# A change to a kernel

A Trainium2 kernel in raw Bass. Each change is traced through the code before it is run; then its result is given, and at the end why.

## The inputs

From the reference program:

~~~python
D_MODEL = 1024
BATCH = 1
SEQ = 512
DEPTH = 1
EPS = 1e-6
POOL_WINDOWS = (2, 4, 8, 16)
POOL_GROUPS = 4
POOL_WIDTH = D_MODEL // 2
POOL_GROUP_DIM = POOL_WIDTH // POOL_GROUPS
DN_HEADS = 8
DN_HEAD_DIM = 128
DN_WIDTH = DN_HEADS * DN_HEAD_DIM
CONV_WIDTH = 4
CHUNK = 64
PEER_HEADS = 8
N_KEYS = 128
N_EXPERTS = N_KEYS * N_KEYS
PEER_TOPK = 16
PEER_HALF = 128
PEER_QUERY_DIM = 2 * PEER_HALF
PEER_BLOCK = 64
SPLIT_POINTS = (
    POOL_WIDTH,
    POOL_WIDTH + 3 * DN_WIDTH,
    POOL_WIDTH + 4 * DN_WIDTH,
    POOL_WIDTH + 4 * DN_WIDTH + DN_HEADS,
    POOL_WIDTH + 4 * DN_WIDTH + 2 * DN_HEADS,
    POOL_WIDTH + 4 * DN_WIDTH + 2 * DN_HEADS + D_MODEL,
)
IN_COLS = POOL_WIDTH + 4 * DN_WIDTH + 2 * DN_HEADS + 2 * D_MODEL
HEAD_DIM = 64
NSA_HEADS = 8
NSA_KV_HEADS = 2
SWA_HEADS = 8
SWA_KV_HEADS = 2
CMP_BLOCK = 32
CMP_STRIDE = 16
CMP_HIDDEN = 256
SLC_BLOCK = 64
N_SELECT = 16
NSA_WINDOW = 512
SWA_WINDOW = 128
Q_BLOCK = 128
RMS_EPS = 1e-6
NEG = -1e30
def setup_inputs(seed=0):
    out = dict(first_inputs(seed))
    for name, value in second_inputs(seed + 1).items():
        if name != "x":
            out[name + "_2"] = value
    return out
def setup_inputs(seed=0):
    import zlib
    import numpy as np
    out = dict(_drawn_inputs(seed))
    spreads = {}
    factors = {'b_ada_2': 4.03, 'g_post_2': 2.67, 'pe_cmp_k_2': 64.0, 'pe_cmp_v_2': 8.0}
    for name, (base, spread) in spreads.items():
        noise = np.random.default_rng([zlib.crc32(name.encode()), seed]).standard_normal(out[name].shape)
        drawn = base * np.exp(spread * noise) if base else spread * noise
        out[name] = __import__('jax').numpy.asarray(drawn.astype(out[name].dtype))
    for name, factor in factors.items():
        out[name] = (out[name] * factor).astype(out[name].dtype)
    return out
~~~

## The kernel

This version passes the check below. Parts that the changes do not touch are left out, as marked.

~~~python
import numpy as np
import concourse.bass as bass
from concourse import mybir
from contextlib import ExitStack
D = 1024
S = 512
P = 128
KT = D // P
TT = S // P
HEADS = 8
HD = 128
TOPK = 16
# ... lines 13 to 17 left out
ND = 384
# ... lines 19 to 22 left out
AHEAD = 32
# ... lines 24 to 28 left out
LEVELS = 7
# ... lines 30 to 53 left out
class Steps:
    def __init__(self, sem, first, names):
        self.sem, self.at = sem, {}
        for name in first:
            self.at[0, name] = len(self.at) + 1
        for rnd in range(HEADS // 2):
            for name in names:
                if name[0] != "+":
                    self.at[rnd, name] = len(self.at) + 1
                elif rnd < HEADS // 2 - 1:
                    self.at[rnd + 1, name[1:]] = len(self.at) + 1
    def done(self, rnd, name):
        return self.at[rnd, name]
def program(nc, x_in, stream, params_in, consts_in, keys_in, out):
# ... lines 68 to 77 left out
    with ExitStack() as ctx:
        def sb(name, cols, dt=f32):
            return ctx.enter_context(nc.sbuf_tensor(name, [P, cols], dt))
        def sem(name):
            return ctx.enter_context(nc.semaphore(name))
# ... lines 83 to 91 left out
        work = sb("work", 31600)
        ps = ctx.enter_context(nc.psum_tensor("ps", [P, 8, 512], f32))
        def const(name):
            a, w = CONST[name]
            return consts[:, a:a + w]
# ... lines 97 to 99 left out
        ident, ones, upper, iota = (const(n) for n in ("ident", "ones", "upper", "iota"))
        ADA_PART, ADA_BANK = (0, 32, 64), 4
        def view(base, at, *dims):
            n = int(np.prod(dims))
            assert at + n <= base.shape[1], (at, dims)
            v = base[:, at:at + n]
            if len(dims) == 1:
                return v
            names = "abcde"[:len(dims)]
            return v.rearrange(f"p ({' '.join(names)}) -> p {' '.join(names)}", **dict(zip(names, dims)))
        def over(ap, axis, n):
            v = ap.unsqueeze(axis)
            shape = list(v.shape)
            shape[axis] = n
            return v.broadcast_to(shape)
        XT = view(acts, 0, KT, S)
        XN = view(acts, KT * S, KT, S)
        class Region:
            def __init__(self, base, at=0):
                self.base, self.at = base, at
            def take(self, *dims):
                v = view(self.base, self.at, *dims)
# ... lines 122 to 134 left out
        r1 = Region(work)
# ... lines 136 to 138 left out
        pool_tmp = Region(work, SIDE - 2 * (16 + S)).take(2, 16 + S)
        RAW, CONV = r1.take(2, 3 + S), r1.take(2, S)
        class Slot:
            def __init__(self, region):
                t = region.take
                self.sq, self.ed, self.et, self.df = t(2, S), t(TT, HD), t(TT, HD), t(TT, HD)
                self.lk, self.t, self.tt, self.vb = t(TT, HD), t(TT, HD), t(TT, HD), t(TT, HD)
                self.kt, self.state, self.r, self.vn = t(TT, HD), t(HD), t(HD), t(HD)
# ... lines 147 to 156 stand in the diff
        QP = r2.take(4, S)
        PICK_AT = r2.at
        keys = r2.take(16, P)
        SC, SC2, CAND2 = r2.take(2, TT, P), r2.take(TT, P), r2.take(TT, 128)
        V1, I1 = r2.take(TT, 16, TOPK), r2.take(TT, 16, TOPK)
        BITS = r2.take(4, 512)
# ... lines 163 to 174 left out
        VE = view(acts, GE_AT + 2 * S, 2, S)
        I1T, I2T, GTT = TR.take(LD), TR.take(LD), TR.take(LD)
        def split_at(name, base, at, *dims):
            t = nc.alloc_sbuf_tensor_at(name, [P, int(np.prod(dims))], mybir.dt.float32r, offset=base + 4 * at)
            return view(t, 0, *dims)
        XH, XL = split_at("x_hi", work_at, 0, KT, S), split_at("x_lo", work_at, 4096, KT, S)
        DH, RING_LO = split_at("down_hi", work_at, 28672, 2, 1024), split_at("ring_lo", ring_at, 0, RING, 1024)
        r3 = Region(work, 8192)
# ... lines 183 to 188 left out
        UH, KEEP = split_at("up_hi", work_at, 8192, 4, 1024), view(work, 12288, (EXPERTS_A - KEPT) // 2, TU, 2, P)
        WH, WL = split_at("act_hi", work_at, 16384, 4, LD), split_at("act_lo", work_at, 16384 + 4 * LD, 4, LD)
        HD_IN = view(work, 18432, 2, GROUP // 2, TU, 2, P)
        GG = view(work, 26624, 2, CD, RING, BLOCK_T)
        ROW = view(work, 20480, ROWS, 1024)
        YTOK = (view(work, 25600, 1024), view(work, 6144, 1024))
        Y_BACK = view(work, 4096, TU, 1024)
# ... lines 196 to 198 left out
        SEL_L, TILE_L, TILE_Q = view(PF_FLAT, 0, 2, 2 * P), view(PF_FLAT, 4 * P, 2 * P), view(PF_FLAT, 6 * P, 2 * P).bitcast(u32)
        I1F_FLAT = I1F.rearrange("p c n j -> p (c n j)")
        LOOK_T, COL_L, COL_V, COL_W = view(I1F_FLAT, 0, 2 * P), *(view(I1F_FLAT, 2 * P + x, 1) for x in range(3))
# ... lines 202 to 211 left out
        r5 = Region(work)
# ... lines 213 to 215 left out
        SQ1 = view(work, 0, KT, S)
# ... lines 217 to 219 left out
        Q_TURNED = view(work, r5.at + KT * S + 2048, 2, S)
        X_HI2, W_HI2 = split_at("xn_hi_2", work_at, r5.at, KT, S), split_at("w_hi_2", work_at, r5.at + KT * S, 2, 1024)
        assert r5.at + KT * S + 3072 <= 31600
        r6 = Region(work, 16 * S)
        KK = r6.take(5, S)
        r6 = Region(work, 30 * S)
        XC, CB, HID = r6.take(2, 2, S), r6.take(2, 16, 62), r6.take(2, 2, 62)
        GT2 = view(work, 16 * S, 16, S)
# ... lines 228 to 254 left out
        V_STEPS = ["vb", "gu", "bkk", "diff", "l", "ltm", "tt", "t"]
        V_STEPS += ["at"]
        for l in range(1, LEVELS):
            T_STEPS += [f"x{l}"] + [f"tr{l - 1}"] * (l > 1) + [f"tx{l}"]
            A_STEPS += [f"x{l}"] + [f"tt{l - 1}"] * (l > 1)
            V_STEPS += [f"u{l}"]
        T_ENDS, A_ENDS = [[], []], [[], []]
        for c in range(TT):
            V_STEPS += [f"r{c}"] * (c > 0) + [f"s{c}"] * (c < TT - 1) + [f"o{c}"]
            for p in range(2):
                T_ENDS[p] += [f"pq{c}"] * (c > 0) + [f"v{c}", f"os{c}"] + ["+sumsq"] * (c == p + 1)
                A_ENDS[p] += [f"vn{c}"] + ["+sq"] * (c == p)
# ... lines 267 to 273 stand in the diff
            "sc_done", "sc_ready", "topk_done", "cand_ready"))
        cand_used, picked, ident_half = sem("cand_used"), sem("picked"), sem("ident_half_ready")
        gd_ready, ge_ready, gate_ready = sem("gd_ready"), sem("ge_ready"), sem("gate_ready")
        turned, turned_read = sem("turned"), sem("turned_read")
        onehot_a, onehot_b, gated_a = sem("onehot_a"), sem("onehot_b"), sem("gated_a")
        ada_rows, ada_turned = sem("ada_rows"), sem("ada_turned")
# ... lines 280 to 307 left out
        UNITS = [(kind, 2 * t + side) for t in range(4) for kind in ("cmp", "slc", "win") for side in range(2)] + [("swa", h) for h in range(8)]
# ... lines 309 to 355 left out
        def pair_side(v, level, side):
            return v.rearrange("p (a s n) -> p a s n", s=2, n=2 ** level)[:, :, side, :]
# ... lines 358 to 367 left out
        block = ctx.enter_context(nc.Block())
        @block.sync
        def _(sp):
            for q in range(4):
                sp.dma_start(view(acts, q * 2 * S, 2 * S), x_in[:, q * 2 * S:(q + 1) * 2 * S]).then_inc(x_part[q], 16)
# ... lines 373 to 503 left out
        @block.gpsimd
        def _(pool):
            g_ = nc.gpsimd
# ... lines 507 to 513 left out
            first = const("first").rearrange("p (g n) -> p g n", g=4)
            for g in range(4):
                pool.wait_ge(bank_free[g], 1)
                src = XA[:, g, :]
                for x in range(g + 1):
                    dst = pool_tmp[:, x % 2, :]
                    link(g_.tensor_tensor(dst[:, 16:], src[:, 16:], src[:, 16 - 2 ** x:16 + S - 2 ** x], ALU.add))
                    src = dst
                link(g_.tensor_tensor(RS16, src[:, 16:32], first[:, g, :], ALU.mult))
                link(g_.tensor_tensor(RS16, RS16, XA[:, g, 16:32], ALU.subtract))
                link(g_.tensor_scalar(src[:, 16:], src[:, 16:], 1.0 / 2 ** (g + 1), None, ALU.mult))
                link(g_.tensor_tensor(XA[:, g, 16:], src[:, 16:], XA[:, g, 16:], ALU.subtract))
                link(g_.tensor_copy(XA[:, g, 16:32], RS16))
            g_.memset(RS16, 0.0).then_inc(pool_ready, 1)
            def add_squares(sq, ready, before, done):
                for k in range(1, KT - 1):
                    pool.wait_ge(ready, before + k + 1)
                    last = g_.tensor_tensor(sq[:, k, :], sq[:, k, :], sq[:, k - 1, :], ALU.add)
# ... lines 532 to 535 left out
            for r in range(HEADS // 2):
                def each(fn, steps=1):
                    for p in range(2):
                        if own[p]:
                            pool.wait_ge(dG[p].sem, own[p])
                        fn(p, 2 * r + p, slots[p])
                        own[p] += steps
                def mask(p, h, s):
                    pool.wait_ge(dA[p].sem, dA[p].done(r, "sq"))
                    if r:
                        pool.wait_ge(dT[p].sem, dT[p].done(r - 1, "turn_o"))
                    g_.tensor_tensor(s.lk, over(const("strict"), 1, TT), over(beta[:, :, h], 2, P), ALU.mult)\
                        .then_inc(dG[p].sem, 1)
                def kdec(p, h, s):
# ... lines 550 to 564 stand in the diff
            for d in range(KT):
                pool.wait_ge(bank_free[d % 4], (60 + d) // 4 + 1)
                g_.tensor_tensor(XN[:, d, :], GT[:, d, :], GT[:, 8 + d, :], ALU.add).then_inc(merged, 1)
            add_squares(SQ1, norm_sq, SQ_FFN, norm_acc)
            for h in range(8):
                pool.wait_ge(topk_done, 2 * h + 2)
# ... lines 571 to 573 left out
                g_.tensor_tensor(CAND[:, :, 0:64].rearrange("p c (a b) -> p c a b", a=4),
                                 over(a[:, :, 0:4], 3, 16), over(b, 2, 4), ALU.add)
                g_.tensor_tensor(CAND[:, :, 64:112].rearrange("p c (a b) -> p c a b", a=12),
                                 over(a[:, :, 4:16], 3, 4), over(b[:, :, 0:4], 2, 12), ALU.add).then_inc(cand_ready, 1)
# ... lines 578 to 648 left out
            for d in range(KT):
                pool.wait_ge(bank_free[(121 + d) % 4], (121 + d) // 4 + 1)
                g_.tensor_tensor(XN[:, d, :], GT2[:, d, :], GT2[:, 8 + d, :], ALU.add).then_inc(merged, 1)
# ... lines 652 to 654 left out
            g_.tensor_tensor(XT[:, 1, :], XT[:, 1, :], ZZ[:, 1, :], ALU.add).then_inc(pool_out, 1)
            pool.wait_ge(dup_done, 64)
        @block.scalar
        def _(act):
# ... lines 659 to 680 left out
            def root(n, bank, eps):
                act.wait_ge(norm_sum, n)
                nc.scalar.activation(rtok, ps[:, bank, 0:TT], ACT.Sqrt, bias=eps).then_inc(rs_out, 1)
# ... lines 684 to 763 left out
            for r in range(HEADS // 2):
                def each(fn, steps=1):
                    for p in range(2):
                        if own[p]:
                            act.wait_ge(dA[p].sem, own[p])
                        fn(p, 2 * r + p, slots[p], 4 * p)
                        own[p] += steps
                def four(v):
                    return v.rearrange("p c t -> p (c t)")
                def sq(p, rnd):
                    h, s = 2 * rnd + p, slots[p]
                    if own[p]:
                        act.wait_ge(dA[p].sem, own[p])
                    nc.scalar.activation(s.sq[:, 0, :], QKV[:, h, :], ACT.Square)
                    nc.scalar.activation(s.sq[:, 1, :], QKV[:, 8 + h, :], ACT.Square).then_inc(dA[p].sem, 1)
                    own[p] += 1
                def root_qk(p, rnd):
                    act.wait_ge(dT[p].sem, dT[p].done(rnd, "sumsq"))
                    nc.scalar.activation(slots[p].rqk[:, rnd % 2, :], ps[:, 4 * p + 2, 0:8], ACT.Sqrt, bias=const("eps")[:, 0:1])\
                        .then_inc(dA[p].sem, 1)
                    own[p] += 1
                if r == 0:
                    for p in range(2):
                        sq(p, 0)
                    for p in range(2):
                        root_qk(p, 0)
                def ktok(p, h, s, b):
                    act.wait_ge(dT[p].sem, dT[p].done(r, "turn"))
                    nc.scalar.activation(four(s.kt), ps[:, b, :], ACT.Copy).then_inc(dA[p].sem, 1)
                def e(p, h, s, b):
                    act.wait_ge(dV[p].sem, dV[p].done(r, "diff"))
                    nc.scalar.activation(s.ed, s.ed, ACT.Exp, scale=-1.0)
                    nc.scalar.activation(s.et, s.et, ACT.Exp).then_inc(dA[p].sem, 1)
                    gl = ps[:, b, :].rearrange("p (c t) -> p c t", c=TT)[:, :, P - 1]
                    nc.scalar.activation(s.egl, gl, ACT.Exp)
                    nc.scalar.activation(s.edl, s.df[:, :, P - 1], ACT.Exp).then_inc(dA[p].sem, 1)
                def lts(p, h, s, b):
                    act.wait_ge(dV[p].sem, dV[p].done(r, "ltm"))
                    nc.scalar.activation(four(s.df), ps[:, b + 2, :], ACT.Copy).then_inc(dA[p].sem, 1)
                each(ktok)
                nc.scalar.activation(zero_exp[:, 6:7], eps_norm, ACT.Exp)
                if r:
                    z_high(r - 1)
                each(e, 2)
                each(lts)
# ... lines 809 to 818 stand in the diff
                def osq(c):
                    for p, s in enumerate(slots):
                        act.wait_ge(dV[p].sem, dV[p].done(r, f"o{c}"))
                        nc.scalar.activation(s.ed[:, c, :], s.t[:, c, :], ACT.Square, accum_out=s.oss[:, c:c + 1])
                more = r < HEADS // 2 - 1
                for c in range(TT):
                    def vn(p, h, s, b):
                        act.wait_ge(dT[p].sem, dT[p].done(r, f"v{c}"))
                        nc.scalar.activation(s.vn, ps[:, b + 1, 0:P], ACT.Copy).then_inc(dA[p].sem, 1)
                    each(vn)
                    if c < 2 and more:
                        sq(c, r + 1)
# ... lines 831 to 838 left out
                def oroot(p, h, s, b):
                    act.wait_ge(dV[p].sem, dV[p].done(r, f"o{TT - 1}"))
                    link(nc.scalar.activation(s.ed[:, TT - 1, :], s.t[:, TT - 1, :], ACT.Square,
                                              accum_out=s.oss[:, TT - 1:TT]))
                    nc.scalar.activation(s.ors, s.oss, ACT.Sqrt, scale=1.0 / HD, bias=const("eps")[:, 0:1])\
                        .then_inc(dA[p].sem, 1)
# ... lines 845 to 848 left out
            act.dma_start(view(acts, 0, KT * S), x_in).then_inc(x_loaded, 16)
# ... lines 850 to 1180 left out
        def _(dve):
# ... lines 1182 to 1195 left out
            def hid_low(t):
                n = nd + t
                dve.wait_ge(tile_hi, SPLIT_BEFORE[nd] + t + 1)
                v.tensor_tensor(RING_LO[:, n % RING, :], ring[:, n % RING, :], hid_tile(t).bitcast(f32),
                                ALU.subtract).then_inc(tile_lo, 1)
            def tile_low(n0, t, hi, i=None, own=None):
# ... lines 1202 to 1204 left out
                v.tensor_tensor(RING_LO[:, n % RING, :], ring[:, n % RING, :], h.bitcast(f32),
                                ALU.subtract).then_inc(tile_lo, 1)
            def x_low(j, k, src, hi, lo):
                dve.wait_ge(xn_hi, 8 * j + k + 1)
                v.tensor_tensor(lo[:, k, :], src[:, k, :], hi[:, k, :].bitcast(f32), ALU.subtract).then_inc(xn_lo, 1)
# ... lines 1210 to 1236 left out
            v.tensor_tensor(BA_LO, param("w_ba"), BA_HI.bitcast(f32), ALU.subtract).then_inc(ba_lo, 1)
# ... lines 1238 to 1259 left out
            for g in range(4):
                dve.wait_ge(yt_ready, g + 1)
                v.scalar_tensor_tensor(XA_LO[:, g, :], ps[:, 4 + g, :], param("pool_scale")[:, g:g + 1],
                                       XA_HI[:, g, :].bitcast(f32), ALU.mult, ALU.subtract).then_inc(ba_lo, 1)
# ... lines 1264 to 1271 left out
            link(v.tensor_tensor(a_in, logits[:, :, 8:16], over(param("dt_bias"), 1, TT), ALU.add))
# ... lines 1273 to 1276 left out
            v.scalar_tensor_tensor(g_log, sp_b, -1.0, over(ea, 1, TT), ALU.mult, ALU.mult).then_inc(ba_v, 1)
# ... lines 1278 to 1291 left out
            for r in range(HEADS // 2):
                def each(fn, steps=1):
                    for p in range(2):
                        if own[p]:
                            dve.wait_ge(dV[p].sem, own[p])
                        fn(p, 2 * r + p, slots[p], 4 * p)
                        own[p] += steps
                def bank(b):
                    return ps[:, b, :].rearrange("p (c t) -> p c t", c=TT)
                def rd(rnd):
                    for p, s in enumerate(slots):
                        f = s.rqk[:, rnd % 2, :]
                        dve.wait_ge(dA[p].sem, dA[p].done(rnd, "root"))
                        link(v.reciprocal(f, f))
                        v.tensor_tensor(s.sq[:, 1, :].rearrange("p (c t) -> p c t", c=TT), over(ident, 1, TT),
                                        over(f[:, TT:2 * TT], 2, P), ALU.mult).then_inc(dV[p].sem, 1)
                        own[p] += 1
                def norm_qk(rnd):
                    for p, s in enumerate(slots):
                        h, f = 8 + 2 * rnd + p, s.rqk[:, rnd % 2, 0:TT]
                        dve.wait_ge(dT[p].sem, dT[p].done(rnd, "spread"))
                        v.tensor_tensor(QKV[:, h, :], QKV[:, h, :], ps[:, 4 * p + 1, :], ALU.mult).then_inc(dV[p].sem, 1)
# ... lines 1314 to 1319 stand in the diff
                def vb(p, h, s, b):
                    dve.wait_ge(dT[p].sem, dT[p].done(r, "turn"))
                    v.tensor_tensor(s.vb, bank(b + 1), over(beta[:, :, h], 2, HD), ALU.mult).then_inc(dV[p].sem, 1)
                    v.tensor_tensor(s.gu, over(upper, 1, TT), over(g_log[:, :, h], 2, P), ALU.mult)\
                        .then_inc(dV[p].sem, 1)
                def bkk(p, h, s, b):
                    dve.wait_ge(dT[p].sem, dT[p].done(r, "gram"))
                    dve.wait_ge(dG[p].sem, dG[p].done(r, "mask"))
                    v.tensor_tensor(s.lk, bank(b + 2), s.lk, ALU.mult).then_inc(dV[p].sem, 1)
                def diff(p, h, s, b):
                    dve.wait_ge(dT[p].sem, dT[p].done(r, "decay"))
                    link(v.tensor_tensor(s.df, bank(b), over(gc[:, :, h], 2, P), ALU.subtract))
                    v.tensor_scalar(s.ed, s.df, 0.0, None, ALU.max)
                    v.scalar_tensor_tensor(s.et, s.df, 0.0, over(NOT_YET, 1, TT), ALU.min, ALU.add).then_inc(dV[p].sem, 1)
                def lower(p, h, s, b):
                    dve.wait_ge(dA[p].sem, dA[p].done(r, "e"))
                    v.tensor_tensor(s.ed, s.ed, s.lk, ALU.mult).then_inc(dV[p].sem, 1)
                def upper_kq(p, h, s, b):
                    dve.wait_ge(dT[p].sem, dT[p].done(r, "kq"))
# ... lines 1339 to 1350 stand in the diff
                    if r and fn is upper_kq:
                        z_low(r - 1)
                for l in range(1, LEVELS):
# ... lines 1354 to 1367 stand in the diff
                for c in range(TT):
                    def r_(p, h, s, b):
                        dve.wait_ge(dT[p].sem, dT[p].done(r, f"pq{c}"))
                        v.scalar_tensor_tensor(s.r, ps[:, b, 0:P], nbeg[:, c, h:h + 1], s.vb[:, c, :],
                                               ALU.mult, ALU.add).then_inc(dV[p].sem, 1)
                    def so(p, h, s, b):
                        dve.wait_ge(dT[p].sem, dT[p].done(r, f"os{c}"))
# ... lines 1375 to 1389 left out
                def dg(p, h, s, b):
                    dve.wait_ge(dA[p].sem, dA[p].done(r, "oroot"))
                    link(v.reciprocal(s.ors, s.ors))
                    v.tensor_tensor(s.lk, over(ident, 1, TT), over(s.ors, 2, P), ALU.mult).then_inc(dV[p].sem, 1)
                def fin(p, h, s, b):
                    dve.wait_ge(dT[p].sem, dT[p].done(r, "turn_o"))
# ... lines 1396 to 1420 left out
            def query_low(t):
                n = nq + t
                dve.wait_ge(tile_hi, SPLIT_BEFORE[nq] + t + 1)
                v.tensor_tensor(RING_LO[:, n % RING, :], ring[:, n % RING, :], query_tile(t).bitcast(f32),
                                ALU.subtract).then_inc(tile_lo, 1)
            def raw_low(d):
                dve.wait_ge(x_hi, d + 1)
                v.scalar_tensor_tensor(RAW_LO[:, d, :], XT[:, d, :], w_ffn[:, d:d + 1], RAW_HI[:, d, :].bitcast(f32),
                                       ALU.mult, ALU.subtract).then_inc(x_lo, 1)
# ... lines 1430 to 1458 left out
            def look_low(t):
                dve.wait_ge(look_hi, t + 1)
                hi = SH[:, t // GROUP % 2, t % GROUP, :]
                v.tensor_tensor(SL[:, t // GROUP % 2, t % GROUP, :], ring[:, (LOOK0 + t) % RING, :], hi.bitcast(f32),
                                ALU.subtract).then_inc(look_lo, 1)
# ... lines 1464 to 1500 left out
            v.tensor_copy(IDENT_H, ident).then_inc(ident_half, 1)
# ... lines 1502 to 1517 left out
            for z in range(2):
                rank = PF[:, z, :, :, :].rearrange("p c h k -> p (c h) k")
                idx = I1F.rearrange("p c (h z) j -> p (c h) z j", z=2)[:, :, z, :]
                for j in range(TOPK):
                    v.scalar_tensor_tensor(PICK[z][:, j, :].rearrange("p (n k) -> p n k", k=TOPK), rank, float(j),
                                           over(idx[:, :, j], 2, TOPK), ALU.is_equal, ALU.mult).then_inc(picked, 1)
# ... lines 1524 to 1528 left out
            v.tensor_tensor(TOP, TOP, over(GSUM, 3, TOPK), ALU.mult).then_inc(gate_ready, 1)
# ... lines 1530 to 1619 left out
            def low_act(b, i=None):
                dve.wait_ge(w_hi, nth((b + 1, 8), i))
                halves = [w[:, b % 4, :].rearrange("p (c t) -> p c t", c=TU) for w in (WL, WH)]
                v.tensor_tensor(halves[0], acts_of(b), halves[1].bitcast(f32),
                                ALU.subtract).then_inc(w_done, 1)
# ... lines 1625 to 1647 left out
            v.tensor_tensor(SHIFT[:, :, 1], mod[:, 0:KT], SHIFT[:, :, 0].bitcast(f32), ALU.subtract).then_inc(shift, 1)
            def sum_low(d):
                dve.wait_ge(x_hi, 2 * KT + d + 1)
                v.scalar_tensor_tensor(SUM_LO[:, d, :], XT[:, d, :], w_mid[:, d:d + 1], SUM_HI[:, d, :].bitcast(f32),
                                       ALU.mult, ALU.subtract).then_inc(x_lo, 1)
# ... lines 1653 to 1678 left out
            for k in range(KT + 1):
# ... lines 1680 to 1686 left out
                if k:
                    dve.wait_ge(xn_hi, 8 * X_IN2 + k)
                    v.scalar_tensor_tensor(X_LO[:, k - 1, :], XN[:, k - 1, :], mod[:, k - 1:k],
                                           X_HI2[:, k - 1, :].bitcast(f32), ALU.add, ALU.subtract).then_inc(xn_lo, 1)
            def fill_low(t):
                n = in2_seq(t)
                dve.wait_ge(tile_hi, SPLIT_BEFORE[n0] + t + 1)
                v.tensor_tensor(RING_LO[:, n % RING, :], ring[:, n % RING, :], W_HI2[:, t % 2, :].bitcast(f32),
                                ALU.subtract).then_inc(tile_lo, 1)
# ... lines 1696 to 1719 left out
            def scale(u):
# ... lines 1721 to 1726 left out
                for i in range(TT):
# ... lines 1728 to 1734 left out
                    bank, c0 = score_at(kind, i)
# ... lines 1736 to 1769 left out
            def out_low(t):
                n = no + t
                dve.wait_ge(tile_hi, SPLIT_BEFORE[no] + t + 1)
                v.tensor_tensor(RING_LO[:, n % RING, :], ring[:, n % RING, :], out_tile(t).bitcast(f32),
                                ALU.subtract).then_inc(tile_lo, 1)
# ... lines 1775 to 1822 left out
        def _(pe):
            def mm(o, lhsT, rhs, start=True, stop=True):
                return nc.tensor.matmul(o, lhsT, rhs, start=start, stop=stop, skip_group_check=True)
# ... lines 1826 to 1878 left out
            def sum_squares(sq, all_but_last, n, ready, squares, bank=SUM_BANK):
# ... lines 1880 to 1882 left out
                sum_tokens(sq, KT - 1, bank, False, True).then_inc(norm_sum, 1)
            def spread_rstd(n, bank=SUM_BANK):
                pe.wait_ge(norm_diag, n)
                mm(ps[:, bank, :], ones, RS[:, :]).then_inc(norm_bc, 1)
# ... lines 1887 to 1900 left out
            for g in range(4):
                mm(ps[:, 4 + g, :], param("pool_w")[:, g * P:(g + 1) * P], XA[:, g, 16:]).then_inc(pooly_done, 1)
            pe.wait_ge(ba_lo, 2)
            for k in range(KT):
                ks = slice(k * 16, (k + 1) * 16)
                last = three(ps[0:16, 4, :], BA_HI[:, ks], BA_LO[:, ks], X_HI1[:, k, :], X_LO[:, k, :], k == 0, k == KT - 1)
            last.then_inc(ba_done, 1)
            def pool_up(u):
                n, m = STREAM["pool_up"] + u, 52 + 2 * u
                pe.wait_ge(tile_lo, SPLIT_BEFORE[0] + n + 1)
                for o in range(2):
                    pe.wait_ge(bank_free[(m + o) % 4], (m + o) // 4)
                    for k in range(4):
                        pe.wait_ge(ba_lo, k + 2)
                        ks = slice(o * 512 + k * P, o * 512 + (k + 1) * P)
# ... lines 1916 to 1920 left out
            for c in range(TT):
                last = nc.tensor.transpose(ps[:, 5, c * 16:(c + 1) * 16], BA_ROWS[:, c * P:(c + 1) * P], ident[0:16, 0:16])
# ... lines 1923 to 1926 left out
            mm(ps[:, 6, 0:TT * 8], upper, g_log.rearrange("p c h -> p (c h)")).then_inc(gc_done, 1)
# ... lines 1928 to 1930 left out
            def fill(n):
                for x in range(filled[0], filled[0] + n):
# ... lines 1933 to 1937 left out
                    last = mm(ps[p0:p0 + 1, 3 + 4 * (j // 4), (j % 4) * P:(j % 4 + 1) * P], param("c")[:, k:k + 1],
# ... lines 1939 to 1944 left out
            for r in range(HEADS // 2):
                def each(fn):
                    for p in range(2):
                        fn(p, 2 * r + p, slots[p], 4 * p)
                def sumsq(p, rnd):
                    pe.wait_ge(dA[p].sem, dA[p].done(rnd, "sq"))
                    for x in range(8):
                        last = mm(ps[:, 4 * p + 2, x:x + 1], slots[p].sq[:, x // 4, (x % 4) * P:(x % 4 + 1) * P], ones[:, 0:1])
                    last.then_inc(dT[p].sem, 1)
                def spread(rnd):
                    for p, s in enumerate(slots):
                        pe.wait_ge(dV[p].sem, dV[p].done(rnd, "rd"))
                        mm(ps[:, 4 * p + 1, :], ones, s.sq[:, 1, :]).then_inc(dT[p].sem, 1)
                if r == 0:
                    for p in range(2):
                        sumsq(p, 0)
                    spread(0)
                def four(bank, lhsT, rhs=None):
                    for c in range(TT):
# ... lines 1964 to 1969 stand in the diff
                    four(b + 1, lambda c: QKV[:, 16 + h, c * P:(c + 1) * P])\
                        .then_inc(dT[p].sem, 1)
                    if r:
                        pe.wait_ge(dV[p].sem, dV[p].done(r - 1, "fin"))
                    four(b + 2, lambda c: QKV[:, 8 + h, c * P:(c + 1) * P], lambda c: QKV[:, 8 + h, c * P:(c + 1) * P])\
                        .then_inc(dT[p].sem, 1)
                def kq(p, h, s, b):
                    pe.wait_ge(dV[p].sem, dV[p].done(r, "vb"))
                    four(b + 1, lambda c: QKV[:, 8 + h, c * P:(c + 1) * P], lambda c: QKV[:, h, c * P:(c + 1) * P])\
                        .then_inc(dT[p].sem, 1)
                def decay(p, h, s, b):
                    pe.wait_ge(dV[p].sem, dV[p].done(r, "gu"))
                    pe.wait_ge(dA[p].sem, dA[p].done(r, "ktok"))
# ... lines 1983 to 1993 stand in the diff
                    fill(n)
                    lt(p, 2 * r + p, slots[p], 4 * p)
                for p, n in ((0, 6), (1, 6)):
                    fill(n)
# ... lines 1998 to 2017 stand in the diff
                for c in range(TT):
                    def pq(p, h, s, b):
                        pe.wait_ge(dV[p].sem, dV[p].done(r, f"o{c - 1}"))
                        mm(ps[:, b, 0:P], QKV[:, 8 + h, c * P:(c + 1) * P], s.state)
                        mm(ps[:, b, P:2 * P], QKV[:, h, c * P:(c + 1) * P], s.state).then_inc(dT[p].sem, 1)
                    def vnew(p, h, s, b):
                        pe.wait_ge(dV[p].sem, dV[p].done(r, f"r{c}" if c else f"u{LEVELS - 1}"))
                        mm(ps[:, b + 1, 0:P], s.tt[:, c, :], s.r if c else s.vb[:, 0, :]).then_inc(dT[p].sem, 1)
                    def outs(p, h, s, b):
                        pe.wait_ge(dA[p].sem, dA[p].done(r, f"vn{c}"))
                        pe.wait_ge(dG[p].sem, dG[p].done(r, "kdec"))
                        last = mm(ps[:, b + 1, P:2 * P], s.et[:, c, :], s.vn)
                        if c < TT - 1:
                            last = mm(ps[:, b + 1, 2 * P:3 * P], s.kt[:, c, :], s.vn)
                        last.then_inc(dT[p].sem, 1)
# ... lines 2033 to 2036 left out
                def turn_o(p, h, s, b):
                    pe.wait_ge(dV[p].sem, dV[p].done(r, "dg"))
                    four(b + 2, lambda c: s.t[:, c, :], lambda c: s.lk[:, c, :]).then_inc(dT[p].sem, 1)
# ... lines 2040 to 2048 left out
            for j in range(KT):
                last = mm(ps[:, ADA_BANK, 3 * j:3 * j + 3], ADA_ROWS[0:65, j * P:(j + 1) * P], ident[0:65, 0:65:32])
# ... lines 2051 to 2056 left out
            def query_pair(t, ready, hi, lo, k):
                pe.wait_ge(x_lo, ready + k + 1)
                ks = slice(k * P, (k + 1) * P)
# ... lines 2060 to 2076 left out
            for hz in range(1, 17):
                t = hz + 1
                if 4 <= t < 16:
                    pe.wait_ge(tile_lo, SPLIT_BEFORE[nq] + t + 1)
                    pe.wait_ge(bank_free[t % 4], (76 + t) // 4)
                    for k in range(KT):
                        ks = slice(k * P, (k + 1) * P)
# ... lines 2084 to 2095 left out
            def hidden(a, i=None):
# ... lines 2097 to 2099 left out
                cols = S if a < AHEAD else ND
# ... lines 2101 to 2114 left out
            def gate_tokens(x, i):
# ... lines 2116 to 2118 left out
                for u in range(4):
                    slot = 4 * (x % 4) + u
                    mm(ps[:, 4 + x % 4, u * P:(u + 1) * P], ONE_B[:, slot, :], ONE_A[:, slot, :]).then_inc(token_mm, 1)
# ... lines 2122 to 2273 left out
            def scores(u):
# ... lines 2275 to 2279 left out
                for i, own in {"cmp": ((0, 1), (2, 0), (1, 1), (3, 0)), "swa": ((1, 1), (2, 0), (0, 1), (3, 0))}.get(
# ... lines 2281 to 2288 left out
                    bank, c0 = score_at(kind, i)
# ... lines 2290 to 2307 left out
            def values(u):
# ... lines 2309 to 2313 left out
                def side(par, cols, v, pt, start, stop):
# ... lines 2315 to 2386 left out
def lay_out(inputs):
    a = {k: np.asarray(v) for k, v in inputs.items()}
    one = {k: v[0] for k, v in a.items()}
# ... lines 2390 to 2408 left out
    rows = lambda v: np.broadcast_to(v.reshape(1, -1), (P, v.size))
# ... lines 2410 to 2425 left out
    both = np.stack([one["peer_keys_1"], one["peer_keys_2"]], axis=1)
# ... lines 2427 to 2443 left out
~~~

## The check

Each version is built for the chip and then run in the instruction-level simulator with its race detector on. The run must end, and the outputs must be finite and agree with the reference within bounds. A version can fail by a data race, a semaphore race, a deadlock, NaN or inf, wrong values, a read of memory that it has not written, or a refusal by the build. The simulator fills memory that was never written with NaN and refuses most reads of bytes that still belong to an earlier tile.

## Change 1, to the kernel above

~~~diff
--- before.py
+++ after.py
@@ -147,10 +147,17 @@
                 self.rqk = t(2, 8)
                 self.egl, self.edl, self.oss, self.ors = t(TT), t(TT), t(TT), t(TT)
                 self.gu = self.sq[:, 0, :].rearrange("p (c t) -> p c t", c=TT)
-                self.x = self.sq[:, 1, :].rearrange("p (c t) -> p c t", c=TT)
+                compact = lambda v: v.rearrange("p c t -> p (c t)").rearrange("p (z c t) -> p z c t", z=2, c=TT)
+                self.lkd, self.ltd, self.lto = compact(self.lk)[:, 0], self.df[:, :, 0:64], self.df[:, :, 64:P]
+                self.td, self.ttd = compact(self.t)[:, 0], compact(self.t)[:, 1]
+                self.xd = self.sq[:, 1, 0:TT * 32].rearrange("p (c t) -> p c t", c=TT)
+                self.xo = self.sq[:, 1, 0:TT * 64].rearrange("p (c t) -> p c t", c=TT)
         slots = [Slot(Region(acts)), Slot(Region(work, SIDE))]
         ADA_ROWS = view(work, SIDE, 8 * P)
         NOT_YET = view(work, 31400, P)
+        BLOCK_D = view(work, 30592, LEVELS, 64)
+        IDENT_D = BLOCK_D[:, LEVELS - 1, :]
+        OWN = [(slice(64 * z, 64 * z + 64), slice(64 * z, 64 * z + 64)) for z in range(2)]
         IN_HI = -(-r1.at // 8) * 8
         r2 = Region(work)
         r2.take(2 * KT * S)
@@ -267,7 +274,7 @@
         dT = [Steps(sem(f"delta_pe_{p}"), ["sumsq", "spread"], T_STEPS + T_ENDS[p] + ["+spread", "turn_o"]) for p in range(2)]
         dA = [Steps(sem(f"delta_act_{p}"), ["sq", "root"], A_STEPS + A_ENDS[p] + ["+root", "oroot"]) for p in range(2)]
         dV = [Steps(sem(f"delta_dve_{p}"), ["rd", "norm"], V_STEPS + ["+rd", "dg", "+norm", "fin"]) for p in range(2)]
-        dG = [Steps(sem(f"delta_pool_{p}"), [], ["mask", "lk1", "lk2", "kdec"] + [f"lk{l}" for l in range(3, LEVELS)])
+        dG = [Steps(sem(f"delta_pool_{p}"), [], ["mask", "lk1", "lk2", "kdec"] + [f"lk{l}" for l in range(3, LEVELS - 1)])
               for p in range(2)]
         merged = sem("merged")
         sc_done, sc_ready, topk_done, cand_ready = (sem(n) for n in (
@@ -550,15 +557,14 @@
                     pool.wait_ge(dA[p].sem, dA[p].done(r, "eg"))
                     g_.tensor_tensor(s.kt, s.kt, over(s.edl, 2, HD), ALU.mult).then_inc(dG[p].sem, 1)
                 each(mask)
-                for l in range(1, LEVELS):
+                for l in range(1, LEVELS - 1):
                     def lk(p, h, s):
                         if l == 1:
                             pool.wait_ge(dA[p].sem, dA[p].done(r, "lts"))
                             pool.wait_ge(dV[p].sem, dV[p].done(r, "l"))
                         else:
                             pool.wait_ge(dT[p].sem, dT[p].done(r, f"x{l - 1}"))
-                        m = const("block")[:, l * P:(l + 1) * P]
-                        g_.tensor_tensor(s.lk, s.df, over(m, 1, TT), ALU.mult).then_inc(dG[p].sem, 1)
+                        g_.tensor_tensor(s.lkd, s.ltd, over(BLOCK_D[:, l, :], 1, TT), ALU.mult).then_inc(dG[p].sem, 1)
                     each(lk)
                     if l == 2:
                         each(kdec)
@@ -809,10 +815,19 @@
                 for l in range(1, LEVELS):
                     def x(p, h, s, b):
                         act.wait_ge(dT[p].sem, dT[p].done(r, f"x{l}"))
-                        nc.scalar.activation(four(s.x), ps[:, b, :], ACT.Copy).then_inc(dA[p].sem, 1)
+                        if l < LEVELS - 1:
+                            nc.scalar.activation(four(s.xd), ps[:, b, 0:TT * 32], ACT.Copy).then_inc(dA[p].sem, 1)
+                        else:
+                            nc.scalar.activation(four(s.xo[64:P]), ps[64:P, b, 0:TT * 64], ACT.Copy).then_inc(dA[p].sem, 1)
                         if l > 1:
                             act.wait_ge(dT[p].sem, dT[p].done(r, f"tr{l - 1}"))
-                            nc.scalar.activation(four(s.tt), ps[:, b + 1, :], ACT.Copy).then_inc(dA[p].sem, 1)
+                        if 1 < l < LEVELS - 1:
+                            nc.scalar.activation(four(s.ttd), ps[:, b + 1, 0:TT * 64], ACT.Copy).then_inc(dA[p].sem, 1)
+                        elif l > 1:
+                            for rows, cols in reversed(OWN):
+                                last = nc.scalar.activation(s.tt[rows, :, cols], ps[rows, b + 1, 0:TT * 64]
+                                                            .rearrange("p (c t) -> p c t", c=TT), ACT.Copy)
+                            last.then_inc(dA[p].sem, 1)
                     each(x, 1 if l == 1 else 2)
                     if r == HEADS // 2 - 1 and l in (2, 3, 4):
                         hid_high(l - 2)
@@ -1314,6 +1329,12 @@
                         v.tensor_scalar(f, f, HD ** -0.5, None, ALU.mult)
                         own[p] += 1
                 if r == 0:
+                    for rows, cols in OWN:
+                        v.tensor_copy(BLOCK_D[rows, 0:LEVELS - 1, :],
+                                      const("block").rearrange("p (l n) -> p l n", n=P)[rows, 0:LEVELS - 1, cols])
+                        v.tensor_copy(IDENT_D[rows, :], ident[rows, cols])
+                    for s in slots:
+                        v.memset(s.tt[64:P, :, 0:64], 0.0)
                     rd(0)
                     norm_qk(0)
                     link(v.tensor_scalar(NOT_YET, upper, 1.0, 1e30, ALU.subtract, ALU.mult))
@@ -1339,12 +1360,13 @@
                     v.tensor_tensor(s.et, bank(b + 1), s.et, ALU.mult).then_inc(dV[p].sem, 1)
                 def level0(p, h, s, b):
                     dve.wait_ge(dT[p].sem, dT[p].done(r, "lt"))
-                    v.tensor_tensor(s.tt, bank(b + 2), over(const("block")[:, 0:P], 1, TT), ALU.mult).then_inc(dV[p].sem, 1)
+                    v.tensor_tensor(s.ttd, bank(b + 2)[:, :, 0:64],
+                                    over(BLOCK_D[:, 0, :], 1, TT), ALU.mult).then_inc(dV[p].sem, 1)
                     dve.wait_ge(dV[p].sem, dV[p].done(r, "ltm"))
-                    v.tensor_tensor(s.tt, over(ident, 1, TT), s.tt, ALU.subtract).then_inc(dV[p].sem, 1)
+                    v.tensor_tensor(s.ttd, over(IDENT_D, 1, TT), s.ttd, ALU.subtract).then_inc(dV[p].sem, 1)
                 def t1(p, h, s, b):
                     dve.wait_ge(dT[p].sem, dT[p].done(r, "t1"))
-                    v.tensor_copy(s.t, bank(b)).then_inc(dV[p].sem, 1)
+                    v.tensor_copy(s.td.rearrange("p c t -> p (c t)"), ps[:, b, 0:TT * 64]).then_inc(dV[p].sem, 1)
                 for fn, steps in ((vb, 2), (bkk, 1), (diff, 1), (lower, 1), (level0, 2),
                                   (t1, 1), (upper_kq, 1)):
                     each(fn, steps)
@@ -1354,14 +1376,13 @@
                     def up(p, h, s, b):
                         dve.wait_ge(dT[p].sem, dT[p].done(r, f"tx{l}"))
                         dve.wait_ge(dV[p].sem, dV[p].done(r, "t" if l == 1 else f"u{l - 1}"))
-                        def less(x, side, pb):
-                            o = pair_side(x, l, side)
-                            return v.tensor_tensor(o, o, ps[:, b + 2, pb:pb + 256].rearrange("p (a n) -> p a n", n=2 ** l),
-                                                   ALU.subtract)
                         if l < LEVELS - 1:
-                            less(s.t.rearrange("p c t -> p (c t)"), 0, 0).then_inc(dV[p].sem, 1)
+                            o = pair_side(s.td.rearrange("p c t -> p (c t)"), l, 0)
+                            v.tensor_tensor(o, o, ps[:, b + 2, 0:TT * 32].rearrange("p (a n) -> p a n", n=2 ** l),
+                                            ALU.subtract).then_inc(dV[p].sem, 1)
                         else:
-                            less(s.tt.rearrange("p c t -> p (c t)"), 1, 256).then_inc(dV[p].sem, 1)
+                            v.tensor_scalar(s.tt[0:64, :, 64:P], ps[0:64, b + 2, 0:TT * 64].rearrange("p (c t) -> p c t", c=TT),
+                                            -1.0, None, ALU.mult).then_inc(dV[p].sem, 1)
                     each(up)
                     if r == HEADS // 2 - 1 and l in (2, 3, 4):
                         hid_low(l - 2)
@@ -1964,6 +1985,10 @@
                         o = ps[:, bank, c * P:(c + 1) * P]
                         last = mm(o, lhsT(c), rhs(c)) if rhs else nc.tensor.transpose(o, lhsT(c), ident)
                     return last
+                def diagonal(bank, n, c, lhsT, rhs=lambda rows: IDENT_D[rows, :]):
+                    for rows, cols in OWN:
+                        last = mm(ps[rows, bank, c * n:(c + 1) * n], lhsT(rows, cols), rhs(rows))
+                    return last
                 def turn(p, h, s, b):
                     pe.wait_ge(dV[p].sem, dV[p].done(r, "norm"))
                     four(b, lambda c: QKV[:, 8 + h, c * P:(c + 1) * P])
@@ -1983,11 +2008,16 @@
                     mm(ps[:, b, :], ones, s.gu.rearrange("p c t -> p (c t)")).then_inc(dT[p].sem, 1)
                 def lt(p, h, s, b):
                     pe.wait_ge(dV[p].sem, dV[p].done(r, "l"))
-                    four(b + 2, lambda c: s.ed[:, c, :]).then_inc(dT[p].sem, 1)
+                    for c in range(TT):
+                        mm(ps[0:64, b + 2, c * P:(c + 1) * P], s.ed[:, c, 0:64], ident)
+                        last = mm(ps[64:P, b + 2, c * P:c * P + 64], s.ed[:, c, 64:P], ident[:, 64:P])
+                    last.then_inc(dT[p].sem, 1)
                 def t1(p, h, s, b):
                     pe.wait_ge(dV[p].sem, dV[p].done(r, "tt"))
                     pe.wait_ge(dA[p].sem, dA[p].done(r, "lts"))
-                    four(b, lambda c: s.tt[:, c, :]).then_inc(dT[p].sem, 1)
+                    for c in range(TT):
+                        last = diagonal(b, 64, c, lambda rows, cols: s.ttd[rows, c, :])
+                    last.then_inc(dT[p].sem, 1)
                 for fn in (turn, decay, kq):
                     each(fn)
                 for p, n in ((0, 15), (1, 3)):
@@ -1998,20 +2028,28 @@
                     t1(p, 2 * r + p, slots[p], 4 * p)
                 for l in range(1, LEVELS):
                     def lx(p, h, s, b):
-                        pe.wait_ge(dG[p].sem, dG[p].done(r, f"lk{l}"))
+                        if l < LEVELS - 1:
+                            pe.wait_ge(dG[p].sem, dG[p].done(r, f"lk{l}"))
                         pe.wait_ge(dV[p].sem, dV[p].done(r, "t" if l == 1 else f"u{l - 1}"))
-                        four(b, lambda c: s.lk[:, c, :], lambda c: s.t[:, c, :]).then_inc(dT[p].sem, 1)
+                        for c in range(TT):
+                            if l < LEVELS - 1:
+                                last = diagonal(b, 32, c, lambda rows, cols: s.lkd[rows, c, :],
+                                                lambda rows: pair_side(s.td[rows, c, :], l, 0))
+                            else:
+                                last = mm(ps[64:P, b, c * 64:(c + 1) * 64], s.lto[0:64, c, :], s.td[0:64, c, :])
+                        last.then_inc(dT[p].sem, 1)
                         if l > 1:
                             pe.wait_ge(dV[p].sem, dV[p].done(r, "at"))
-                            four(b + 1, lambda c: s.t[:, c, :]).then_inc(dT[p].sem, 1)
+                            for c in range(TT):
+                                last = diagonal(b + 1, 64, c, lambda rows, cols: s.td[rows, c, :])
+                            last.then_inc(dT[p].sem, 1)
                     def tx(p, h, s, b):
                         pe.wait_ge(dA[p].sem, dA[p].done(r, f"x{l}" if l == 1 else f"tt{l - 1}"))
                         for c in range(TT):
                             if l < LEVELS - 1:
-                                last = mm(ps[:, b + 2, c * 64:(c + 1) * 64], s.tt[:, c, :], pair_side(s.x[:, c, :], l, 0))
+                                last = diagonal(b + 2, 32, c, lambda rows, cols: s.ttd[rows, c, :], lambda rows: s.xd[rows, c, :])
                             else:
-                                last = mm(ps[:, b + 2, 256 + c * 64:256 + (c + 1) * 64], s.x[:, c, :],
-                                          pair_side(s.tt[:, c, :], l, 1))
+                                last = mm(ps[0:64, b + 2, c * 64:(c + 1) * 64], s.xo[64:P, c, :], s.tt[64:P, c, 64:P])
                         last.then_inc(dT[p].sem, 1)
                     each(lx)
                     each(tx)
~~~

### Trace

1. The hunks, in order.
- Slot: `x` goes; new views `lkd` (first 256 columns of `lk`), `ltd`/`lto` (halves of `df`), `td`/`ttd` (columns 0:256 and 256:512 of `t`), `xd`, `xo` (in `sq[:, 1]`). `BLOCK_D` at `work` 30592:31040, `IDENT_D` its level 6, `OWN`.
- `dG` loses `lk6`.
- Pool: `lk` runs for l = 1..5 on `lkd`, `ltd`, `BLOCK_D`.
- ACT `x`: copies bank b to `xd`/`xo`, bank b+1 to `ttd` or to the diagonal blocks of `tt`.
- DVE at r == 0: fills `BLOCK_D`, `IDENT_D`, zeroes `tt[64:P, :, 0:64]`.
- DVE `level0`, `t1`, `up`: compact views.
- PE: `diagonal`; `lt`, `t1`, `lx`, `tx` become 64-partition matmuls. ACT `lts` is unchanged.

2. Semaphore counts. `dG` holds mask, lk1, lk2, kdec, lk3, lk4, lk5: 7 a round. Pool increments mask, five `lk`, and `kdec` after l = 2: 7, in that order. PE waits for `lk{l}` only at l < 6. ACT `x` increments once at l = 1 and twice otherwise, l = 6 included (`last.then_inc`). PE increments once per `lt`, `t1`, `x`, `tr`, `tx`. DVE `level0` gives 2, `up` 1. The tables match.

3. `BLOCK_D` placement and first reads. It ends at 31040, below `NOT_YET` at 31400. `SIDE` is left out, so an overlap with slot 1 cannot be formed as a sum. DVE writes it before `rd(0)`; PE reads `IDENT_D` after `tt`, Pool reads after `l`, both later increments from the same FIFO queue. DVE's own read in `level0` comes after waits on `dV` own counts that later instructions raised. The copies keep source and destination on the same partitions (0:64, 64:128). This closes.

4. Does `lts` read PSUM that `lt` no longer writes? `lt` writes `ps[0:64, b + 2, c*P:(c+1)*P]` and `ps[64:P, b + 2, c*P:c*P+64]`; the block at partitions 64:128, columns c*128+64..c*128+128 is left alone. `lts` copies the whole `ps[:, b + 2, :]` to `df`. Earlier in each round `four(b + 2, ...)` wrote the whole bank with the gram matrix, so those bytes are written and finite. They land in `df[64:P, :, 64:P]`; `lto` is read only as `s.lto[0:64, c, :]`. The stale block is never used.

5. Values. `mm(ps[0:64], ed[:, c, 0:64], ident)` gives rows 0:64 of L^T; the second matmul gives L22^T on partitions 64:128, columns 0:64. So `ltd` holds both diagonal blocks and `lto[0:64]` holds L21^T. At l = 6, `lx` forms L21·T11 into `xo[64:P]`; `tx` forms (L21 T11)^T·T22^T, and `up` negates it into `tt[0:64, :, 64:P]`, the upper right block of T^T. The lower left block is the zero from the memset; no printed line writes `tt[64:P, :, 0:64]` again. At l = 1, `pair_side(td[rows, c, :], 1, 0)` has 16 × 2 = 32 columns, at l = 5 1 × 32, matching n = 32 and `xd`. The algebra holds.

6. Aliases in SBUF. `td` and `ttd` share `t`. `s.t` of round r−1 is read by `turn_o`; `level0` writes `ttd` after `lt` of round r, a later matmul increment, and matmuls finish in order. `lkd` at l is rewritten after `x{l-1}`; at l = 1 after `l`, which read `lk`. ACT rewrites `ttd` after `tr{l-1}`, which follows `tx{l-1}` on PE. `td` is updated by `up` after `tx{l}`, which follows `tr{l-1}`. These orders hold.

7. PSUM writes from two row tiles. The Trainium skill, "TensorE: Matmul & The Clock Gate", states that a matmul's tile row comes from the start partition of `lhsT`/`rhs` and its column from the output's start partition. In `diagonal`, with c = 0 in `t1`:
- first: `mm(ps[0:64, b, 0:64], ttd[0:64, 0, :], IDENT_D[0:64, :])`, tile (0, 0);
- second: `mm(ps[64:128, b, 0:64], ttd[64:128, 0, :], IDENT_D[64:128, :])`, tile (64, 64).
Both write bank b, back to back, with no semaphore between them; then c = 1, 2, 3 alternate the same way. The same page says such row tiles run concurrently.

8. Is this a collision? The Trainium skill, "PSUM — Partial Sum Buffer", quotes the vendor that different row tiles may not access one bank at the same time and that software must separate them. Its measured error is for one bank × quadrant, and it reports that different quadrants of one bank ran clean for pairs of engines. Here tile (0, 0) writes quadrants 0–1 and tile (64, 64) quadrants 2–3 of every bank, throughout `t1`, `lx` and `tx` for l ≤ 5. The vendor rule taken per bank is broken; taken per bank × quadrant it is kept. The next step looks for a pair in the same quadrant.

9. Same-quadrant pairs across row tiles.
- `lx` at l = 6: row tile 0 writes `ps[64:P, b]`. The earlier writer there was row tile 64 at `x5`; between them stand the wait on `u5`, which follows `tx5`. Ordered.
- Right after it, `diagonal(b + 1, ...)` goes to another bank.
- `tx` at l = 6: row tile 64 writes `ps[0:64, b + 2]`, after the wait on `tt5`, which ACT raises after `tr5`; PE raised that after `x6`, itself behind `u5`. The earlier write `tx5` is complete.
- `lt` uses full 128-row operands for both matmuls: two column tiles.
- Slot 0 uses banks 0–2, slot 1 banks 4–6, `fill` banks 3 and 7.
No two row tiles meet unsynchronised in one bank × quadrant.

10. Cross-engine PSUM. ACT reads bank b after `x{l}` while PE writes b+1; PE rewrites bank b after `u{l}`, which follows ACT's `x{l}` through `tx{l}`. `tr{l}` rewrites b+1 after ACT's `tt{l-1}` by the same chain. `up` reads b+2 after `tx{l}`. `level0` reads b+2 before `ltm`, which `lts` waits for. With `start=True` on every matmul of `lt`, `t1`, `lx` and `tx` nothing accumulates in their banks, so cleared bits do no harm there.

11. Legality. Tile positions are 0 or 64; `lhsT` and `rhs` start on the same partition in each call; PSUM writes are fp32; DVE takes at most one PSUM input; Pool touches SBUF only. The two ACT copies at l = 6 write interleaved but disjoint partitions of `tt`, disjoint also from the memset block.

12. Weighing. Counts, aliases, values and first writes close. The riskiest new access is the unsynchronised pair in `diagonal`, two row tiles in one bank; `ps[rows, bank, ...]` with `rows` from `OWN` keeps them in separate quadrants, the unit in which the collision was measured. A detector that works per bank would report a data race; that and the unseen `SIDE` remain the open risks. The forecast is a pass.

Verdict before the run: it passes the check (chance of passing: 62 in 100).

### Result

The version passed the check. It also gave the right result on a Trainium2 chip.

## Why change 1 passed

A near version failed with a data race:

~~~text
PsumBankConflict: PSUM bank conflict (core 0): PE WRITE(ps) and the earlier PE WRITE(ps) both use PSUM bank 2, partitions 0-31, and nothing orders them: the earlier instruction is PE instruction #1450 and engine PE is only synchronized with PE instructions through #1426. PSUM collision: two Tensor Engine matmuls from different row tiles (stationary operands at SBUF partitions 0 and 64, tiling mode 64x64) write the same PSUM bank quadrant (partitions 0-63 and 0-63) without ordering. The PE array runs different row tiles of one tiling mode concurrently; on trn2 this is NRT error 1004 (PSUM_COLLISION) at 4 or more fp32 columns per matmul and silently wrong sums at 1-2 columns.
[cut]
~~~

From that version to this one:

~~~diff
--- before.py
+++ after.py
@@ -149,5 +149,5 @@
                 self.gu = self.sq[:, 0, :].rearrange("p (c t) -> p c t", c=TT)
                 compact = lambda v: v.rearrange("p c t -> p (c t)").rearrange("p (z c t) -> p z c t", z=2, c=TT)
-                self.lkd, self.ltd, self.lto = compact(self.lk)[:, 0], compact(self.df)[:, 0], compact(self.df)[:, 1]
+                self.lkd, self.ltd, self.lto = compact(self.lk)[:, 0], self.df[:, :, 0:64], self.df[:, :, 64:P]
                 self.td, self.ttd = compact(self.t)[:, 0], compact(self.t)[:, 1]
                 self.xd = self.sq[:, 1, 0:TT * 32].rearrange("p (c t) -> p c t", c=TT)
@@ -1361,5 +1361,5 @@
                 def level0(p, h, s, b):
                     dve.wait_ge(dT[p].sem, dT[p].done(r, "lt"))
-                    v.tensor_tensor(s.ttd, ps[:, b + 2, 0:TT * 64].rearrange("p (c t) -> p c t", c=TT),
+                    v.tensor_tensor(s.ttd, bank(b + 2)[:, :, 0:64],
                                     over(BLOCK_D[:, 0, :], 1, TT), ALU.mult).then_inc(dV[p].sem, 1)
                     dve.wait_ge(dV[p].sem, dV[p].done(r, "ltm"))
@@ -2010,6 +2010,6 @@
                     pe.wait_ge(dV[p].sem, dV[p].done(r, "l"))
                     for c in range(TT):
-                        diagonal(b + 2, 64, c, lambda rows, cols: s.ed[rows, c, cols])
-                        last = mm(ps[0:64, b + 2, (TT + c) * 64:(TT + c + 1) * 64], s.ed[64:P, c, 0:64], IDENT_D[64:P, :])
+                        mm(ps[0:64, b + 2, c * P:(c + 1) * P], s.ed[:, c, 0:64], ident)
+                        last = mm(ps[64:P, b + 2, c * P:c * P + 64], s.ed[:, c, 64:P], ident[:, 64:P])
                     last.then_inc(dT[p].sem, 1)
                 def t1(p, h, s, b):
~~~

The place most open to failure is PSUM written by 64-row matmuls from two row tiles with no semaphore between them. The deciding rule comes from the message: two row tiles of one tiling mode may not write the same bank quadrant unordered. The Trainium skill, "PSUM — Partial Sum Buffer", measured that error per bank × quadrant, while the vendor sentence it quotes is stricter and speaks of the whole bank. `diagonal` breaks the stricter reading, yet this version passed and was right on the chip.

In the near version, `lt` ran `diagonal(b + 2, 64, c, ...)`, whose first matmul has its operands at partition 0 and writes `ps[0:64]`. It then ran `mm(ps[0:64, b + 2, ...], s.ed[64:P, c, 0:64], IDENT_D[64:P, :])`, with operands at partition 64 writing the same partitions. The message gives bank 2, stationary partitions 0 and 64, outputs 0-63 and 0-63. That is likely this pair in slot 0, where b = 0.

This version uses `s.ed[:, c, 0:64]` and `s.ed[:, c, 64:P]`: all 128 rows from partition 0, one row tile, two column tiles. In `diagonal`, `rows` from `OWN` keeps the row tiles in separate quadrants. The two crossed matmuls at l = 6 stand behind the waits on `u5` and `tt5`.

The trace in hindsight. No step's conclusion is found false; only a word in step 11 is wrong, since the two ACT copies at l = 6 write partitions 64:128 and 0:64, which are separate halves and not interleaved. Step 9 decided it: it listed same-quadrant pairs across row tiles and noted that `lt` uses full 128-row operands, the very lines that differ from the failing version. Step 8 found the right unit, and step 12 still left a per-bank detector open; the pass and the message settle it as bank × quadrant. Step 3 rested on the unseen `SIDE`; the run shows no harmful overlap. Step 2 leaned on the left-out start of the PE and ACT step tables. The banks that step 9 gives for `fill` come from a partly printed function.

To carry over. When a change splits matmuls into 64-row tiles, list for each its operand start partition and its output bank and partitions. Two different row tiles of one tiling mode writing one bank quadrant need a wait or an explicit drain between them, since PE queue order does not separate them.
